# A change to a kernel

A Trainium2 kernel in raw Bass. Each change is traced through the code before it is run; then its result is given, and at the end why.

## The inputs

From the reference program:

~~~python
D_MODEL = 1024
BATCH = 1
SEQ = 128
DEPTH = 2
DEC_BATCH = 1
DEC_SEQ = 512
PAST_LEN = 128
GRID_W = 64
N_BRANCH = 4
BR_W = 512
H_A = 4
DK_A = 128
DV_A = 128
CHUNK = 64
CONV_K = 3
HY_BANDS = 16
HY_EMB = 1 + 2 * HY_BANDS
HY_FF = 64
H_C = 4
DH_C = 128
WIN_R = 8
WIN_C = 16
H_D = 4
DQK_D = 64
DV_D = 128
Q_BLOCK = 128
ROPE_BASE = 10000.0
EPS = 1e-6
N_A = 4 * BR_W + 4 * H_A
N_B = 4 * BR_W
N_C = 4 * BR_W
N_D = 4 * BR_W
N_IN = N_A + N_B + N_C + N_D
kernel_name = 'hybrid_prefix_diffusion_trunk_step'
~~~

The reference program's inputs, by name, type and shape:

~~~text
x_prompt: float32 [1, 128, 1024]
x_sample: float32 [1, 512, 1024]
state_gdn: float32 [1, 2, 2, 4, 128, 128]
cache_nat_kv: float32 [1, 2, 2, 4, 128, 128]
cache_diff_kv: float32 [1, 2, 2, 4, 128, 128]
c: float32 [1, 1024]
c_ctx: float32 [1024]
w_mod: float32 [2, 1024, 3072]
b_mod: float32 [2, 3072]
g_pre: float32 [2, 1024]
g_post: float32 [2, 1024]
w_in: float32 [2, 1024, 8208]
gdn_conv: float32 [2, 3, 1536]
gdn_a_log: float32 [2, 2, 4]
gdn_dt_bias: float32 [2, 2, 4]
gdn_norm: float32 [2, 128]
hy_conv: float32 [2, 3, 1536]
hy_w1: float32 [2, 33, 64]
hy_b1: float32 [2, 64]
hy_w2: float32 [2, 64, 64]
hy_b2: float32 [2, 64]
hy_w3: float32 [2, 64, 1024]
hy_b3: float32 [2, 1024]
hy_decay: float32 [2, 1024]
hy_skip: float32 [2, 2, 512]
nat_rpb: float32 [2, 4, 15, 31]
diff_lam: float32 [2, 4, 64]
diff_norm: float32 [2, 128]
w_branch: float32 [2, 4, 512, 1024]
w_merge: float32 [2, 1024, 4096]
b_merge: float32 [2, 4096]
w_out: float32 [2, 1024, 1024]
~~~

## The kernel

This version passes the check below. Parts that the changes do not touch are left out, as marked.

~~~python
import concourse.bass as bass
from concourse import mybir
from contextlib import ExitStack
import math
import numpy as np
DEPTH, D, NT, SAMPLE, PROMPT = 2, 1024, 640, 512, 128
HALF = NT // 2
TILES, KT, HEADS, W = 5, 8, 4, 128
GRID_W, WIN_R, WIN_C = 64, 8, 16
BANDS, HY_EMB, HY_FF = 16, 33, 64
EPS = 1e-6
LEVELS = 7
SP1 = NT + 1
CONV_TILE = [0, 128, 256, 384, 513]
BIAS_W = 14 * GRID_W
RING, SPLITS = 2, 2
MOD_RING = 4
UNIT, MERGE_BLOCKS = 4, 12
MOD_BLOCKS, BRANCH_BLOCKS, OUT_BLOCKS = 24, HEADS * UNIT + MERGE_BLOCKS, 8
BRANCH_PROJ = HEADS * UNIT + 8
SPLIT_BLOCKS = 4 * BRANCH_BLOCKS + OUT_BLOCKS
# ... lines 22 to 26 left out
def program(nc, I, O):
    f32, f32r, u8 = mybir.dt.float32, mybir.dt.float32r, mybir.dt.uint8
    ALU, ACT, AX = mybir.AluOpType, mybir.ActivationFunctionType, mybir.AxisListType
    ctx = ExitStack()
    with ctx:
        def sb(name, shape, dt=f32):
            return ctx.enter_context(nc.sbuf_tensor(name, [shape[0], int(np.prod(shape[1:]))], dt))
# ... lines 34 to 40 left out
        h_hi_v, h_lo_v = view(h_hi, KT, NT), view(h_lo, KT, NT)
# ... lines 42 to 49 left out
        tmp640 = sb("tmp640", [128, NT])
# ... lines 51 to 55 left out
        swap = sb("swap", [128, 128])
        dist = sb("dist", [128, TILES])
        neg_half = sb("neg_half", [128, 16])
# ... lines 59 to 68 left out
        lam_s = sb("lam_s", [128, 8])
# ... lines 70 to 78 left out
        stat = sb("stat", [128, 64])
        AREA = 16800
        area = sb("area", [128, AREA])
        class Area:
            def __init__(self, at=0):
                self.at = at
            def take(self, *dims):
                n = int(np.prod(dims))
                v = view(area, *dims, at=self.at)
                self.at += n
                assert self.at <= AREA, self.at
                return v
        psum_a = [ctx.enter_context(nc.psum_tensor(f"proj{i}", [128, 1024], f32)) for i in range(2)]
        M = ctx.enter_context(nc.psum_tensor("mix", [128, 2048], f32))
# ... lines 93 to 100 left out
            def at(self, layer, n):
                return layer * (self.per * self.step) + n * self.step + self.first
        def held(eng):
            eng.sem_inc(passed[eng.engine.name], 1)
        def per_unit(name, k=1, step=1, first=0):
            return Signal(name, HEADS * k, step=step, first=first)
        raw_in = [Signal(f"raw_in{s}", MOD_BLOCKS // MOD_RING + (SPLIT_BLOCKS // RING if s < RING else 0), step=16)
                  for s in range(MOD_RING)]
        hi_ready = Signal("weight_hi_ready", SPLIT_BLOCKS, first=RING)
        lo_ready = Signal("weight_lo_ready", SPLIT_BLOCKS, first=RING)
        block_done = Signal("block_done", SPLIT_BLOCKS, first=SPLITS)
        proj_taken = Signal("proj_taken", 4 * BRANCH_PROJ + OUT_BLOCKS, first=2)
# ... lines 113 to 117 left out
        rope_in = [Signal(f"rope_in{i}", 1, step=16) for i in range(2)]
# ... lines 119 to 152 left out
        A_s_out, A_stored = per_unit("A_s_out", step=16), per_unit("A_stored")
        A_o, A_ot, A_y = per_unit("A_o"), per_unit("A_ot"), per_unit("A_y")
        B_const = [Signal(f"B_const{i}", 1, step=16) for i in range(4)]
        B_conv = per_unit("B_conv", 3)
        B_win, B_filt_mm, B_filt = per_unit("B_win"), per_unit("B_filt_mm"), per_unit("B_filt")
        B_h_mm, B_h = per_unit("B_h_mm"), per_unit("B_h")
        B_tr, B_vt, B_u, B_y0, B_inv = (per_unit(n, 2) for n in ("B_tr", "B_vt", "B_u", "B_yf", "B_inv"))
        B_z1, B_y = per_unit("B_z1"), per_unit("B_y")
        def attention(n, dma, once, each):
            return {**{k: per_unit(f"{n}_{k}", step=16) for k in dma}, **{k: per_unit(f"{n}_{k}") for k in once},
# ... lines 163 to 171 stand in the diff
        gate_diag, gate_mm, gate_bc = Signal("gate_diag", 1), Signal("gate_mm", 1), Signal("gate_bc", 1)
        y_sq, y_rn, x_new = Signal("y_sq", 1), Signal("y_rn", 1), Signal("x_new", 1)
        x_back = Signal("x_back", 1, step=16)
        x_reload = Signal("x_reload", 1, step=16)
        x_out = Signal("x_out", 0, step=16)
        pre = Area()
        x_tm = pre.take(TILES, D)
        x_n_v = pre.take(TILES, D)
# ... lines 180 to 183 left out
        end = Area(TILES * D)
# ... lines 185 to 199 left out
        X = a.take(2, TILES, 128)
# ... lines 201 to 203 left out
        S = a.take(2, 128)
# ... lines 205 to 219 left out
        bo = Area(B_over)
        vt_b, Yf, z1 = bo.take(TILES, 128), bo.take(8, 128), bo.take(NT)
        t1, t2 = view(tmp640, 4, 128), view(gate_sg_t, 4, 128)
        c_ = Area()
        qT, kT, vT, gT = c_.take(NT), c_.take(NT), c_.take(NT), c_.take(NT)
        v_t = c_.take(TILES, 128)
        k_p = c_.take(128)
        ctx_k, ctx_v = c_.take(128), c_.take(128)
        bias = c_.take(BIAS_W)
# ... lines 229 to 238 stand in the diff
            return v.rearrange("p (b c) -> p b c", b=2)
        def raw_uses(n):
            return n // RING + (MOD_BLOCKS // MOD_RING + 1)
        def base(b):
# ... lines 243 to 249 stand in the diff
        def start(eng):
            eng.wait_ge(started, 1)
        block = ctx.enter_context(nc.Block())
        @block.sync
        def _(sp):
            for s in Signal.all:
                if s.per and s.first:
                    sp.sem_inc(s.sem, s.first)
            sp.drain().then_inc(started, 1)
            start(sp)
            with sp.Fori(0, DEPTH) as layer:
                def load(slot, src):
                    sp.dma_start(raw[:, slot, :, :], src.rearrange("p (k c) -> p k c", k=KT)).then_inc(raw_in[slot].sem, raw_in[slot].step)
# ... lines 263 to 290 left out
        def _(pool):
            P = nc.gpsimd
            start(pool)
            for dst, src in ((ident, I["ident"]), (ones, I["ones"]), (tri_t, I["tri"]), (strict_t, I["strict"]),
                             (level_in, I["level"]), (swap, I["swap"]), (dist, I["dist"]), (small_t, I["small"]),
                             (vecs_t, I["vecs"]), (cond_raw, I["cond"])):
                pool.dma_start(dst[:, :], src).then_inc(consts_in.sem, 16)
            P.memset(neg_half[:, :], -0.5).then_inc(exponent_set.sem, exponent_set.step)
            pool.dma_start(x_tm[:, 0:4, :], I["x_sample"].rearrange("(t p) d -> p t d", p=128)).then_inc(x_in.sem, x_in.step)
            pool.dma_start(x_tm[:, 4, :], I["x_prompt"]).then_inc(x_in.sem, x_in.step)
            pool.dma_start(O["x"][0:SAMPLE, :], I["x_sample"]).then_inc(x_out.sem, 16)
            pool.dma_start(O["x"][SAMPLE:NT, :], I["x_prompt"]).then_inc(x_out.sem, 16)
            pool.wait_ge(x_out.sem, 32)
# ... lines 304 to 313 stand in the diff
                pool.dma_start(hy_w12[0:HY_FF, :], I["w12"][layer, :, :]).then_inc(layer_in2[2].sem, layer_in2[2].step)
                pool.dma_start(feat[:, :], I["feat"]).then_inc(layer_in2[3].sem, layer_in2[3].step)
                power(layer, x_sq, 1, x_rn, 5)
                pool.wait_ge(h_ready.sem, h_ready.at(layer, KT))
                held(pool)
                pool.wait_ge(hid_sin.sem, hid_sin.at(layer, 2))
                held(pool)
                P.memset(pad, 0.0).then_inc(pad_zero.sem, pad_zero.step)
                with pool.Fori(0, HEADS) as h:
# ... lines 323 to 325 left out
                    pool.dma_start(S, I["state"][layer, h, :, :].rearrange("p (a b) -> p a b", a=2)).then_inc(A_s_in.sem, A_s_in.step)
# ... lines 327 to 349 left out
                with pool.Fori(0, HEADS) as h:
                    pool.wait_ge(C["y"].sem, C["y"].at(layer, h))
                    held(pool)
                    pool.dma_start(ctx_k, I["nat_kT"][layer, h, :, :]).then_inc(C["in0"].sem, C["in0"].step)
                    pool.dma_start(ctx_v, I["nat_v"][layer, h, :, :]).then_inc(C["in1"].sem, C["in1"].step)
                    pool.dma_start(bias, I["bias"][layer, h, :, :]).then_inc(C["in2"].sem, C["in2"].step)
                    pool.wait_ge(C["vt"].sem, C["vt"].at(layer, h + 1))
                    held(pool)
                    pool.dma_start(O["nat"][layer, 0, h, :, :], k_p).then_inc(C["kv0"].sem, C["kv0"].step)
                    pool.dma_start(O["nat"][layer, 1, h, :, :], v_t[:, 4, :]).then_inc(C["kv1"].sem, C["kv1"].step)
                    pool.wait_ge(C["kv0"].sem, C["kv0"].at(layer, h + 1))
                    held(pool)
                    pool.wait_ge(C["kv1"].sem, C["kv1"].at(layer, h + 1))
                    held(pool)
                    P.drain().then_inc(C["stored"].sem, C["stored"].step)
                pool.wait_ge(C["y"].sem, C["y"].at(layer, HEADS))
# ... lines 366 to 386 stand in the diff
                power(layer, y_sq, 1, y_rn, 5)
                pool.wait_ge(x_new.sem, x_new.at(layer, 1))
                held(pool)
                pool.dma_start(O["x"].rearrange("(t p) d -> p t d", p=128), x_tm).then_inc(x_back.sem, x_back.step)
                pool.wait_ge(x_back.sem, x_back.at(layer, 1))
                held(pool)
        @block.tensor
        def _(pe):
# ... lines 395 to 397 left out
            def mm(out, l, r, start=True, stop=True):
                return T.matmul(out, l, r, start=start, stop=stop)
            def tr(out, src):
                return T.transpose(out, src, ident[:, :])
            def product(static, act_hi, act_lo, kts, w0, out, part=None):
                s = static % SPLITS
                pairs = ((w_hi, act_hi), (w_hi, act_lo), (w_lo, act_hi))
                for k in part or range(kts):
                    for j, (w, t) in enumerate(pairs):
                        a, z = (k == 0 and j == 0), (k == kts - 1 and j == 2)
                        mm(out[:, 0:HALF], w[:, s, w0 + k, :], t[:, k, 0:HALF], a, z)
                        last = mm(out[:, 512:512 + HALF], w[:, s, w0 + k, :], t[:, k, HALF:NT], a, z)
                return last
            def project(layer, n, p, static, pstatic, parts=None):
# ... lines 412 to 418 left out
                def piece(i):
                    last = product(*args, part=range(i * KT // parts, (i + 1) * KT // parts))
                    if i == parts - 1:
                        last.then_inc(block_done.sem, block_done.step)
                return piece
            with pe.Fori(0, DEPTH) as layer:
# ... lines 425 to 459 left out
                for k in range(KT):
                    cols = slice(16 * k, 16 * k + 16)
# ... lines 462 to 466 left out
                piece = project(layer, 0, 0, 0, 0, 4)
# ... lines 468 to 484 left out
                def unit(b, h, j, parts=None):
                    return project(layer, h * UNIT + (base(b) + j), h * UNIT + (pbase(b) + j), j, j, parts)
                pe.wait_ge(ab_done.sem, ab_done.at(layer, 1))
                held(pe)
                with pe.Fori(0, HEADS) as h:
# ... lines 490 to 498 left out
                    piece = unit(0, h, 4, 4)
# ... lines 500 to 621 left out
                with pe.Fori(0, HEADS) as h:
# ... lines 623 to 628 left out
                    piece = unit(1, h, 3, 2)
# ... lines 630 to 654 left out
                with pe.Fori(0, HEADS) as h:
# ... lines 656 to 661 left out
                    tr(M[:, 1664:1792], kT[:, SAMPLE:NT]).then_inc(C["tr"].sem, C["tr"].step)
                    for i in range(3):
                        pe.wait_ge(C[f"in{i}"].sem, C[f"in{i}"].at(layer, h + 1))
                    def scores(m):
                        if m:
                            pe.wait_ge(C["mx"].sem, C["mx"].at(layer, h * 5 + m))
                        q = qT[:, 128 * m:128 * m + 128]
                        if m < 4:
                            mm(M[:, 0:512], q, kT[:, 0:SAMPLE])
                            mm(M[:, 512:640], q, ctx_k).then_inc(C["s"].sem, C["s"].step)
                        else:
                            mm(M[:, 512:640], q, kT[:, SAMPLE:NT]).then_inc(C["s"].sem, C["s"].step)
                    scores(0)
                    unit(2, h, 3)
                    pe.wait_ge(C["vt"].sem, C["vt"].at(layer, h + 1))
                    for m in range(5):
                        if m < 4:
                            scores(m + 1)
                        if m < 4:
                            if m % 2 == 0:
                                piece = unit(2, h, 4 + m // 2, 2)
                            piece(m % 2)
                        pe.wait_ge(C["pn"].sem, C["pn"].at(layer, h * 5 + (m + 1)))
                        if m:
                            pe.wait_ge(C["pt"].sem, C["pt"].at(layer, h * 5 + m))
                        for t in range(0 if m < 4 else 4, TILES):
                            last = tr(M[:, 1024 + 128 * t:1152 + 128 * t], s_buf[:, m % 2, 128 * t:128 * t + 128])
                        last.then_inc(C["pt_mm"].sem, C["pt_mm"].step)
                    pe.wait_ge(C["pt"].sem, C["pt"].at(layer, h * 5 + 5))
                    pe.wait_ge(C["mx"].sem, C["mx"].at(layer, h * 5 + 5))
                    for t in range(TILES):
# ... lines 693 to 748 stand in the diff
                    if n == 0:
                        pe.wait_ge(merged_step.sem, merged_step.at(layer, 32))
                    if n >= 2:
                        pe.wait_ge(ytm.sem, ytm.at(layer, n - 1))
                    for t in range(TILES):
                        last = tr(M[:, 1024 * (n % 2) + 128 * t:1024 * (n % 2) + 128 * t + 128],
                                  y_cm[:, n % 2, 128 * t:128 * t + 128])
                    last.then_inc(yt_mm.sem, yt_mm.step)
                pe.wait_ge(gate_diag.sem, gate_diag.at(layer, 1))
                pe.wait_ge(proj_taken.sem, proj_taken.at(layer, pbase(4)))
# ... lines 759 to 769 left out
        def _(act):
            A = nc.scalar
# ... lines 772 to 774 left out
            def copy(out, x, scale=1.0):
                return A.activation(out, x, ACT.Copy, scale=scale)
            def split_hi(layer, n, static):
                r, s = static % RING, static % SPLITS
                act.wait_ge(raw_in[r].sem, raw_in[r].at(layer, raw_uses(n)))
                act.wait_ge(block_done.sem, block_done.at(layer, n - SPLITS + 1))
                copy(w_hi[:, s, :, :], raw[:, r, :, :]).then_inc(hi_ready.sem, hi_ready.step)
            def taken(instruction):
                instruction.then_inc(proj_taken.sem, proj_taken.step)
            act.wait_ge(x_in.sem, 2 * x_in.step)
            with act.Fori(0, DEPTH) as layer:
                def rows(g):
# ... lines 787 to 835 left out
                def unit_hi(b, h, j):
                    split_hi(layer, h * UNIT + (base(b) + j), j)
# ... lines 838 to 875 left out
                def merge(b):
                    def pair(i, q, ahead=True):
                        n = i * 6 + (base(b) + HEADS * UNIT + 3 * q)
                        step = i * 4 + (8 * b + 2 * q)
                        for s in range(2):
                            act.wait_ge(block_done.sem, block_done.at(layer, n + s + 1))
                            act.wait_ge(merged_step.sem, merged_step.at(layer, step + s - 1))
                            taken(A.activation(halves(gate_sg[:, s, :]), banks(psum_a[s]), ACT.Sigmoid,
                                               bias=vecs[:, layer, bass.ds(i * 4 + (V_BMERGE + 8 * b + 2 * q + s), 1)]))
# ... lines 885 to 918 left out
                def evacuate(b, X_, h):
                    for j, dst in enumerate((qT, kT, vT)):
                        taken(copy(halves(dst), banks(head_block(b, h, j)), (128.0 if b == 2 else 64.0) ** -0.5 if j == 0 else 1.0))
                    act.wait_ge(X_["tr"].sem, X_["tr"].at(layer, h + 1))
                    act.wait_ge(X_["stored"].sem, X_["stored"].at(layer, h))
                    copy(v_t, M[:, 1024:1664].rearrange("p (t c) -> p t c", t=5))
                    copy(k_p, M[:, 1664:1792]).then_inc(X_["vt"].sem, X_["vt"].step)
                def gate(b, X_, h):
                    p = head_block(b, h, 3)
                    act.wait_ge(X_["y"].sem, X_["y"].at(layer, h))
                    taken(A.activation(halves(gT), banks(p), ACT.Silu))
                with act.Fori(0, HEADS) as h:
                    evacuate(2, C, h)
                    def probs(m):
                        act.wait_ge(C["mx"].sem, C["mx"].at(layer, h * 5 + (m + 1)))
                        cols = slice(0 if m < 4 else SAMPLE, NT)
                        A.activation(s_buf[:, m % 2, cols], s_buf[:, m % 2, cols], ACT.Exp, bias=stat[:, m:m + 1],
                                               accum_out=stat[:, 8 + m:9 + m]).then_inc(C["p"].sem, C["p"].step)
                    probs(0)
                    gate(2, C, h)
                    for m in range(5):
                        if m < 4:
                            probs(m + 1)
                        act.wait_ge(C["pt_mm"].sem, C["pt_mm"].at(layer, h * 5 + (m + 1)))
                        if m < 4:
                            copy(PT[:, :, 128 * m:128 * m + 128], M[:, 1024:1664].rearrange("p (t c) -> p t c", t=5)).then_inc(C["pt"].sem, C["pt"].step)
                        else:
                            copy(PTp, M[:, 1536:1664]).then_inc(C["pt"].sem, C["pt"].step)
                        if m in (1, 3):
# ... lines 948 to 976 stand in the diff
                copy(gate_b[:, 1, :], psum_a[1][:, :]).then_inc(gate_bc.sem, gate_bc.step)
                for n in range(OUT_BLOCKS):
                    act.wait_ge(block_done.sem, block_done.at(layer, base(4) + n + 1))
                    if n >= 2:
                        act.wait_ge(yt_mm.sem, yt_mm.at(layer, n - 1))
                    taken(copy(halves(y_cm[:, n % 2, :]), banks(psum_a[n % 2])))
                    if n < OUT_BLOCKS - 2:
                        split_hi(layer, base(4) + n + 2, n + 2)
                act.wait_ge(ytm.sem, ytm.at(layer, OUT_BLOCKS))
                held(act)
                for t in range(TILES):
                    A.drain()
# ... lines 989 to 991 left out
        def _(dve):
# ... lines 993 to 999 left out
            def mul(out, a_, b_):
                return tt(out, a_, b_, ALU.mult)
            def add(out, a_, b_):
                return tt(out, a_, b_, ALU.add)
            def fence():
                held(dve)
                dve.drain()
            def over(v, *shape):
                return v.to_broadcast([128, *shape])
            def per_tile(cols):
                return over(cols.unsqueeze(2), TILES, 128)
            def all_tiles(mask):
                return over(mask.unsqueeze(1), TILES, 128)
            def split_lo(layer, n, static):
                r, s = static % RING, static % SPLITS
                dve.wait_ge(raw_in[r].sem, raw_in[r].at(layer, raw_uses(n)))
                dve.wait_ge(hi_ready.sem, hi_ready.at(layer, n + 1))
                tt(w_lo[:, s, :, :], raw[:, r, :, :], w_hi[:, s, :, :].bitcast(f32), ALU.subtract).then_inc(lo_ready.sem, lo_ready.step)
            def split_y(h, sig):
                fence()
                V.tensor_copy(y_hi[:, h, :], tmp640[:, :])
                fence()
                tt(y_lo[:, h, :], tmp640[:, :], y_hi[:, h, :].bitcast(f32), ALU.subtract).then_inc(sig.sem, sig.step)
            def unit_lo(layer, b, h, j):
                split_lo(layer, h * UNIT + (base(b) + j), j)
            def rms(layer, tile, sq, ss, rn, n_ss, done):
                mul(sq, tile, tile)
                fence()
                V.tensor_reduce(stat[:, 0:5], sq, AX.X, ALU.add)
                fence()
                V.tensor_scalar(stat[:, 0:5], stat[:, 0:5], 1.0 / 128, EPS, ALU.mult, ALU.add).then_inc(ss.sem, ss.step)
                dve.wait_ge(rn.sem, rn.at(layer, n_ss))
                mul(tile, tile, per_tile(stat[:, 0:5])).then_inc(done.sem, done.step)
            with dve.Fori(0, DEPTH) as layer:
# ... lines 1034 to 1310 left out
                with dve.Fori(0, HEADS) as h:
# ... lines 1312 to 1316 left out
                            dve.wait_ge(C["pt_mm"].sem, C["pt_mm"].at(layer, h * 5 + (m - 1)))
# ... lines 1318 to 1322 left out
                        V.tensor_reduce(stat[:, m:m + 1], s if m < 4 else s[:, SAMPLE:NT], AX.X, ALU.max, negate=True).then_inc(C["mx"].sem, C["mx"].step)
                    logits(0)
                    unit_lo(layer, 2, h, 5)
                    for m in range(5):
# ... lines 1327 to 1329 left out
                        V.reciprocal(stat[:, 16 + m:17 + m], stat[:, 8 + m:9 + m])
                        fence()
                        cols = slice(0 if m < 4 else SAMPLE, NT)
                        V.tensor_scalar(s_buf[:, m % 2, cols], s_buf[:, m % 2, cols], stat[:, 16 + m:17 + m], None, ALU.mult).then_inc(C["pn"].sem, C["pn"].step)
                        if m in (2, 4):
                            unit_lo(layer, 2, h, 5 + m // 2)
                    dve.wait_ge(C["pv"].sem, C["pv"].at(layer, h + 1))
                    fence()
# ... lines 1338 to 1390 stand in the diff
                for n in range(OUT_BLOCKS):
                    if n < OUT_BLOCKS - 2:
                        split_lo(layer, base(4) + n + 2, n + 2)
                    dve.wait_ge(yt_mm.sem, yt_mm.at(layer, n + 1))
                    V.tensor_copy(y_tm[:, :, 128 * n:128 * n + 128],
                                         M[:, 1024 * (n % 2):1024 * (n % 2) + NT].rearrange("p (t c) -> p t c", t=5)).then_inc(ytm.sem, ytm.step)
                dve.wait_ge(y_ss.sem, y_ss.at(layer, 1))
                V.tensor_scalar(stat[:, 0:5], stat[:, 0:5], 1.0 / D, EPS, ALU.mult, ALU.add).then_inc(y_sq.sem, y_sq.step)
# ... lines 1399 to 1405 left out
def layouts(x):
    f = lambda n: np.ascontiguousarray(np.asarray(x[n]))
    A = np.ascontiguousarray
# ... lines 1409 to 1419 left out
    rows = lambda v: np.broadcast_to(v.reshape(1, DEPTH, -1), (128, DEPTH, v.size // DEPTH))
# ... lines 1421 to 1436 left out
    nat, diff = f("cache_nat_kv")[0], f("cache_diff_kv")[0]
# ... lines 1438 to 1444 left out
    bias = np.concatenate([half(1), half(0)], 2)
# ... lines 1446 to 1499 left out
def kernel(**inputs):
# ... lines 1501 to 1505 left out
    I = {k[3:]: nc.dram_tensor(k, v.shape, mybir.dt.from_np(v.dtype), kind="ExternalInput").ap() for k, v in arrays.items()}
    f32 = mybir.dt.float32
    shapes = {"x": (NT, D), "state": (DEPTH, HEADS, 128, 256), "nat": (DEPTH, 2, HEADS, 128, 128), "diff": (DEPTH, 2, HEADS, 128, 128)}
    O = {k: nc.dram_tensor(f"out_{k}", s, f32, kind="ExternalOutput").ap() for k, s in shapes.items()}
# ... lines 1510 to 1514 left out
~~~

## The check

Each version is built for the chip and then run in the instruction-level simulator with its race detector on. The run must end, and the outputs must be finite and agree with the reference within bounds. A version can fail by a data race, a semaphore race, a deadlock, NaN or inf, wrong values, a read of memory that it has not written, or a refusal by the build. The simulator fills memory that was never written with NaN and refuses most reads of bytes that still belong to an earlier tile.

## Change 1, to the kernel above

~~~diff
--- before.py
+++ after.py
@@ -163,9 +163,10 @@
                     **{k: per_unit(f"{n}_{k}", 5) for k in each}}
         C = attention("C", ("in0", "in1", "in2", "kv0", "kv1"), ("tr", "vt", "pv", "y", "stored"),
                       ("s", "mx", "p", "pn", "pt_mm", "pt"))
-        Dd = attention("D", ("in0", "in1", "kv0", "kv1"), ("tr", "vt", "rope", "ss", "rn", "on", "ot", "y", "stored"),
+        Dd = attention("D", ("in0", "in1", "kv0", "kv1"), ("tr", "vt", "rope", "ss", "rn", "on", "ot", "ox", "y", "stored"),
                        ("s", "p", "pn", "pt_mm", "pt", "pv", "o"))
         Dd["mx"] = per_unit("D_mx", 10)
+        Dd["sw"] = per_unit("D_sw", 4, step=16)
         br_mm, merged_step = Signal("branch_mm", 16), Signal("merged_step", 32, first=2)
         m_split = Signal("merged_split", KT)
         yt_mm, ytm = Signal("y_t", OUT_BLOCKS), Signal("y_tm", OUT_BLOCKS)
@@ -229,10 +230,16 @@
         s_buf = c_.take(4, NT)
         PT = c_.take(TILES, 512)
         PTp = c_.take(128)
-        d_o = c_.take(TILES, 128)
-        d_sq = c_.take(NT)
-        cosT, sinT = c_.take(512), c_.take(512)
-        rope_tmp = c_.take(512)
+        d_ = Area()
+        D_qk, D_g, D_v = ([d_.take(*dims) for _ in range(2)] for dims in ((2, NT), (NT,), (TILES + 1, 128)))
+        D_ck, D_cv = ([d_.take(128) for _ in range(2)] for _ in range(2))
+        D_vT, D_sw = d_.take(NT), d_.take(2, 512)
+        D_p = d_.take(2, 2, NT)
+        D_PT = d_.take(TILES + 1, 128)
+        d_o = d_.take(TILES, 128)
+        d_sq = d_.take(NT)
+        cosT, sinT = d_.take(512), d_.take(512)
+        D_STAT = 56
         def banks(p, at=0):
             return p[:, at:at + 1024].rearrange("p (b c) -> p b c", b=2)[:, :, 0:HALF]
         def halves(v):
@@ -243,7 +250,10 @@
             return b * BRANCH_BLOCKS
         def pbase(b):
             return b * BRANCH_PROJ
-        D_scores = (psum_a[1][:, 0:NT], M[:, 1024:1024 + NT])
+        D_scores = (M[:, 0:NT], M[:, 1024:1024 + NT])
+        D_six = M[:, :].rearrange("p (b c) -> p b c", b=2)[:, :, NT:1024]
+        D_tile = [M[:, x:x + 128] for x in (640, 768, 896, 1664, 1792, 1920)]
+        D_pv = D_tile[TILES]
         AB_AT, GC_AT = 1664, 1792
         N_CONST = 10 * 16
         started = ctx.enter_context(nc.semaphore("started"))
@@ -304,10 +314,10 @@
             pool.wait_ge(consts_in.sem, N_CONST)
             pool.wait_ge(level_cast.sem, 1)
             pool.wait_ge(exponent_set.sem, 1)
-            def power(layer, start_sig, n_wait, done_sig, cols):
+            def power(layer, start_sig, n_wait, done_sig, cols, at=0):
                 pool.wait_ge(start_sig.sem, start_sig.at(layer, n_wait))
                 held(pool)
-                P.tensor_tensor(stat[:, 0:cols], stat[:, 0:cols], neg_half[:, 0:cols], ALU.pow).then_inc(done_sig.sem, done_sig.step)
+                P.tensor_tensor(stat[:, at:at + cols], stat[:, at:at + cols], neg_half[:, 0:cols], ALU.pow).then_inc(done_sig.sem, done_sig.step)
             with pool.Fori(0, DEPTH) as layer:
                 pool.dma_start(lam_in[:, :], I["lam"][layer, :, :].to_broadcast([128, 256])).then_inc(layer_in2[0].sem, layer_in2[0].step)
                 pool.dma_start(ab_w[:, :], I["ab_w"][layer, :, :]).then_inc(layer_in2[1].sem, layer_in2[1].step)
@@ -366,21 +376,35 @@
                 held(pool)
                 pool.dma_start(cosT, I["cos"]).then_inc(rope_in[0].sem, rope_in[0].step)
                 pool.dma_start(sinT, I["sin"]).then_inc(rope_in[1].sem, rope_in[1].step)
-                with pool.Fori(0, HEADS) as h:
-                    pool.wait_ge(Dd["y"].sem, Dd["y"].at(layer, h))
+                def D_context(h):
+                    pool.wait_ge(Dd["y"].sem, Dd["y"].at(layer, max(h - 1, 0)))
                     held(pool)
-                    pool.dma_start(ctx_k, I["diff_kT"][layer, h, :, :]).then_inc(Dd["in0"].sem, Dd["in0"].step)
-                    pool.dma_start(ctx_v, I["diff_v"][layer, h, :, :]).then_inc(Dd["in1"].sem, Dd["in1"].step)
+                    pool.dma_start(D_ck[h % 2], I["diff_kT"][layer, h, :, :]).then_inc(Dd["in0"].sem, Dd["in0"].step)
+                    pool.dma_start(D_cv[h % 2], I["diff_v"][layer, h, :, :]).then_inc(Dd["in1"].sem, Dd["in1"].step)
+                def D_swap(h):
+                    pool.wait_ge(proj_taken.sem, proj_taken.at(layer, h * UNIT + (pbase(3) + 2)))
+                    held(pool)
+                    pool.wait_ge(Dd["rope"].sem, Dd["rope"].at(layer, h))
+                    held(pool)
+                    for r in range(4):
+                        pool.dma_start(D_sw[32 * r:32 * r + 32], D_qk[h % 2][32 * (r ^ 1):32 * (r ^ 1) + 32, :, 0:SAMPLE]).then_inc(Dd["sw"].sem, Dd["sw"].step)
+                D_context(0)
+                D_swap(0)
+                for h in range(HEADS):
                     pool.wait_ge(Dd["vt"].sem, Dd["vt"].at(layer, h + 1))
                     held(pool)
-                    pool.dma_start(O["diff"][layer, 0, h, :, :], k_p).then_inc(Dd["kv0"].sem, Dd["kv0"].step)
-                    pool.dma_start(O["diff"][layer, 1, h, :, :], v_t[:, 4, :]).then_inc(Dd["kv1"].sem, Dd["kv1"].step)
+                    pool.dma_start(O["diff"][layer, 0, h, :, :], D_v[h % 2][:, TILES, :]).then_inc(Dd["kv0"].sem, Dd["kv0"].step)
+                    pool.dma_start(O["diff"][layer, 1, h, :, :], D_v[h % 2][:, 4, :]).then_inc(Dd["kv1"].sem, Dd["kv1"].step)
+                    if h < HEADS - 1:
+                        D_context(h + 1)
                     pool.wait_ge(Dd["kv0"].sem, Dd["kv0"].at(layer, h + 1))
                     held(pool)
                     pool.wait_ge(Dd["kv1"].sem, Dd["kv1"].at(layer, h + 1))
                     held(pool)
                     P.drain().then_inc(Dd["stored"].sem, Dd["stored"].step)
-                    power(layer, Dd["ss"], h + 1, Dd["rn"], 5)
+                    if h < HEADS - 1:
+                        D_swap(h + 1)
+                    power(layer, Dd["ss"], h + 1, Dd["rn"], 5, D_STAT)
                 pool.wait_ge(Dd["y"].sem, Dd["y"].at(layer, HEADS))
                 held(pool)
                 pool.dma_start(x_tm, O["x"].rearrange("(t p) d -> p t d", p=128)).then_inc(x_reload.sem, x_reload.step)
@@ -693,56 +717,116 @@
                         mm(M[:, 0:512], v_t[:, t, :] if t < 4 else ctx_v, PT[:, t, :], t == 0, t == 4)
                     mm(M[:, 512:640], v_t[:, 4, :], PTp).then_inc(C["pv"].sem, C["pv"].step)
                 merge(2, C["y"])
-                with pe.Fori(0, HEADS) as h:
-                    unit(3, h, 2)
-                    pe.wait_ge(Dd["y"].sem, Dd["y"].at(layer, h))
-                    pe.wait_ge(merged_step.sem, merged_step.at(layer, 24))
+                def eighths(b, u0, first, end):
+                    for e in range(first, end):
+                        u, i = u0 + e // KT, e % KT
+                        n, p = base(b) + u, pbase(b) + u
+                        if i == 0:
+                            pe.wait_ge(hi_ready.sem, hi_ready.at(layer, n + 1))
+                            pe.wait_ge(lo_ready.sem, lo_ready.at(layer, n + 1))
+                            pe.wait_ge(proj_taken.sem, proj_taken.at(layer, p - 1))
+                        last = product(u, h_hi_v, h_lo_v, KT, 0, psum_a[u % 2], part=(i,))
+                        if i == KT - 1:
+                            last.then_inc(block_done.sem, block_done.step)
+                def D_values(h):
                     pe.wait_ge(proj_taken.sem, proj_taken.at(layer, h * UNIT + (pbase(3) + 3)))
-                    mm(M[:, 0:512], swap[:, :], qT[:, 0:SAMPLE])
-                    mm(M[:, 512:1024], swap[:, :], kT[:, 0:SAMPLE])
+                    if h:
+                        pe.wait_ge(Dd["o"].sem, Dd["o"].at(layer, h * 5))
+                        pe.wait_ge(Dd["p"].sem, Dd["p"].at(layer, h * 5 + 1))
                     for t in range(TILES):
-                        tr(M[:, 1024 + 128 * t:1152 + 128 * t], vT[:, 128 * t:128 * t + 128])
-                    tr(M[:, 1664:1792], kT[:, SAMPLE:NT]).then_inc(Dd["tr"].sem, Dd["tr"].step)
-                    for i in range(2):
-                        pe.wait_ge(Dd[f"in{i}"].sem, Dd[f"in{i}"].at(layer, h + 1))
-                    unit(3, h, 3)
-                    pe.wait_ge(proj_taken.sem, proj_taken.at(layer, h * UNIT + (pbase(3) + 4)))
-                    pe.wait_ge(Dd["rope"].sem, Dd["rope"].at(layer, h + 1))
-                    pe.wait_ge(Dd["vt"].sem, Dd["vt"].at(layer, h + 1))
-                    def scores(m):
-                        if m:
-                            pe.wait_ge(Dd["p"].sem, Dd["p"].at(layer, h * 5 + m))
-                        for i in range(2):
-                            rows = slice(64 * i, 64 * i + 64)
-                            q = qT[rows, 128 * m:128 * m + 128]
+                        tr(D_tile[t], D_vT[:, 128 * t:128 * t + 128])
+                    tr(D_pv, D_qk[h % 2][:, 1, SAMPLE:NT]).then_inc(Dd["tr"].sem, Dd["tr"].step)
+                def D_score(h, m):
+                    i = h * 5 + m
+                    if m == 0:
+                        pe.wait_ge(Dd["rope"].sem, Dd["rope"].at(layer, h + 1))
+                        pe.wait_ge(Dd["in0"].sem, Dd["in0"].at(layer, h + 1))
+                    if i:
+                        pe.wait_ge(Dd["p"].sem, Dd["p"].at(layer, i))
+                    if i >= 2:
+                        pe.wait_ge(Dd["o"].sem, Dd["o"].at(layer, i - 1))
+                    if m == 1:
+                        pe.wait_ge(Dd["vt"].sem, Dd["vt"].at(layer, h + 1))
+                    for j in range(2):
+                        rows = slice(64 * j, 64 * j + 64)
+                        q, k = D_qk[h % 2][rows, 0, 128 * m:128 * m + 128], D_qk[h % 2][rows, 1, :]
+                        if m < 4:
+                            mm(D_scores[j][:, 0:SAMPLE], q, k[:, 0:SAMPLE])
+                        last = mm(D_scores[j][:, SAMPLE:NT], q, D_ck[h % 2][rows, :] if m < 4 else k[:, SAMPLE:NT])
+                    last.then_inc(Dd["s"].sem, Dd["s"].step)
+                def D_turn(h, m):
+                    i = h * 5 + m
+                    pe.wait_ge(Dd["pn"].sem, Dd["pn"].at(layer, i + 1))
+                    if m < 4:
+                        pe.wait_ge(Dd["p"].sem, Dd["p"].at(layer, i + 2))
+                    if m == 0 and h:
+                        pe.wait_ge(Dd["ox"].sem, Dd["ox"].at(layer, h))
+                    if m == 0:
+                        pe.wait_ge(Dd["vt"].sem, Dd["vt"].at(layer, h + 1))
+                    for t in range(0 if m < 4 else 4, TILES):
+                        last = tr(D_tile[t], D_p[:, i % 2, 0, 128 * t:128 * t + 128])
+                    last.then_inc(Dd["pt_mm"].sem, Dd["pt_mm"].step)
+                def D_mix(h, m):
+                    i = h * 5 + m
+                    if m == 0:
+                        pe.wait_ge(Dd["in1"].sem, Dd["in1"].at(layer, h + 1))
+                    if m:
+                        pe.wait_ge(Dd["o"].sem, Dd["o"].at(layer, i))
+                    pe.wait_ge(Dd["pt"].sem, Dd["pt"].at(layer, i + 1))
+                    first = 0 if m < 4 else 4
+                    for t in range(first, TILES):
+                        v = D_cv[h % 2] if (t == 4 and m < 4) else D_v[h % 2][:, t, :]
+                        last = mm(D_pv, D_PT[:, t, :], v, t == first, t == 4)
+                    last.then_inc(Dd["pv"].sem, Dd["pv"].step)
+                def D_out(h):
+                    pe.wait_ge(Dd["on"].sem, Dd["on"].at(layer, h + 1))
+                    if h < HEADS - 1:
+                        pe.wait_ge(Dd["p"].sem, Dd["p"].at(layer, h * 5 + 7))
+                    for t in range(TILES):
+                        last = tr(D_tile[t], d_o[:, t, :])
+                    last.then_inc(Dd["ot"].sem, Dd["ot"].step)
+                unit(3, 0, 2)
+                unit(3, 0, 3)
+                pe.wait_ge(merged_step.sem, merged_step.at(layer, 24))
+                D_values(0)
+                D_score(0, 0)
+                for h in range(HEADS):
+                    last_head = h == HEADS - 1
+                    def fill(first, end):
+                        eighths(3, 4 * h + 4, first, end)
+                    D_score(h, 1)
+                    fill(0, 3)
+                    if h:
+                        D_out(h - 1)
+                    fill(3, 5)
+                    D_turn(h, 0)
+                    fill(5, 7)
+                    D_mix(h, 0)
+                    fill(7, 8)
+                    for m in range(1, 5):
+                        if m < 4:
+                            D_score(h, m + 1)
+                        elif not last_head:
+                            D_score(h + 1, 0)
+                        at = 6 + 2 * m if last_head else 2 + 6 * m
+                        if not last_head:
+                            fill(at, at + 3)
+                            D_turn(h, m)
+                            fill(at + 3, at + 5 if m < 4 else at + 4)
+                            D_mix(h, m)
+                            fill(at + 5 if m < 4 else at + 4, at + 6 if m < 4 else at + 5)
+                        else:
+                            fill(at, at + 1)
+                            D_turn(h, m)
                             if m < 4:
-                                mm(D_scores[i][:, 0:SAMPLE], q, kT[rows, 0:SAMPLE])
-                            last = mm(D_scores[i][:, SAMPLE:NT], q, ctx_k[rows, :] if m < 4 else kT[rows, SAMPLE:NT])
-                        last.then_inc(Dd["s"].sem, Dd["s"].step)
-                    scores(0)
-                    piece = unit(3, h, 4, 4)
-                    for m in range(5):
-                        if m < 4:
-                            scores(m + 1)
-                            piece(m)
-                        pe.wait_ge(Dd["pn"].sem, Dd["pn"].at(layer, h * 5 + (m + 1)))
-                        if m:
-                            pe.wait_ge(Dd["o"].sem, Dd["o"].at(layer, h * 5 + m))
-                        first = 0 if m < 4 else 4
-                        for t in range(first, TILES):
-                            last = tr(M[:, 128 * t:128 * t + 128], s_buf[:, 2 * (m % 2), 128 * t:128 * t + 128])
-                        last.then_inc(Dd["pt_mm"].sem, Dd["pt_mm"].step)
-                        pe.wait_ge(Dd["pt"].sem, Dd["pt"].at(layer, h * 5 + (m + 1)))
-                        for t in range(first, TILES):
-                            v = ctx_v if (t == 4 and m < 4) else v_t[:, t, :]
-                            last = mm(M[:, NT:NT + 128], PT[:, t, 0:128], v, t == first, t == 4)
-                        last.then_inc(Dd["pv"].sem, Dd["pv"].step)
-                    pe.wait_ge(Dd["p"].sem, Dd["p"].at(layer, h * 5 + 5))
-                    unit(3, h, 5)
-                    pe.wait_ge(Dd["on"].sem, Dd["on"].at(layer, h + 1))
-                    for t in range(TILES):
-                        last = tr(M[:, 128 * t:128 * t + 128], d_o[:, t, :])
-                    last.then_inc(Dd["ot"].sem, Dd["ot"].step)
+                                fill(at + 1, at + 2)
+                            D_mix(h, m)
+                    if last_head:
+                        fill(15, 16)
+                    else:
+                        D_values(h + 1)
+                        fill(31, 32)
+                D_out(HEADS - 1)
                 merge(3, Dd["y"])
                 def back(n):
                     pe.wait_ge(proj_taken.sem, proj_taken.at(layer, pbase(4) + n + 1))
@@ -948,29 +1032,71 @@
                             unit_hi(2, h, 6 + m // 2)
                 merge(2)
                 act.wait_ge(C["stored"].sem, C["stored"].at(layer, HEADS))
-                with act.Fori(0, HEADS) as h:
-                    evacuate(3, Dd, h)
-                    gate(3, Dd, h)
-                    def probs(m):
-                        if m >= 2:
-                            act.wait_ge(Dd["pt_mm"].sem, Dd["pt_mm"].at(layer, h * 5 + (m - 1)))
-                        cols = slice(0 if m < 4 else SAMPLE, NT)
-                        for i in range(2):
-                            act.wait_ge(Dd["mx"].sem, Dd["mx"].at(layer, h * 10 + (2 * m + i + 1)))
-                            last = A.activation(s_buf[:, 2 * (m % 2) + i, cols], D_scores[i][:, cols], ACT.Exp,
-                                                bias=stat[:, 2 * m + i:2 * m + i + 1], accum_out=stat[:, 16 + 2 * m + i:17 + 2 * m + i])
-                        last.then_inc(Dd["p"].sem, Dd["p"].step)
-                    probs(0)
+                def D_hi(u):
+                    split_hi(layer, base(3) + u, u)
+                def D_block(u):
+                    act.wait_ge(block_done.sem, block_done.at(layer, base(3) + u + 1))
+                    return banks(psum_a[u % 2])
+                def D_take(h, j):
+                    p = D_block(h * UNIT + j)
+                    if j < 2:
+                        taken(copy(halves(D_qk[h % 2][:, j, :]), p, 64.0 ** -0.5 if j == 0 else 1.0))
+                    elif j == 2:
+                        taken(copy(halves(D_vT), p))
+                    else:
+                        taken(A.activation(halves(D_g[h % 2]), p, ACT.Silu))
+                def D_values(h):
+                    act.wait_ge(Dd["tr"].sem, Dd["tr"].at(layer, h + 1))
+                    if h >= 2:
+                        act.wait_ge(Dd["stored"].sem, Dd["stored"].at(layer, h - 1))
+                    copy(D_v[h % 2].rearrange("p (b t) c -> p b (t c)", b=2), D_six).then_inc(Dd["vt"].sem, Dd["vt"].step)
+                def D_probs(h, m):
+                    i = h * 5 + m
+                    if i >= 2:
+                        act.wait_ge(Dd["pt_mm"].sem, Dd["pt_mm"].at(layer, i - 1))
+                    cols = slice(0 if m < 4 else SAMPLE, NT)
+                    for j in range(2):
+                        act.wait_ge(Dd["mx"].sem, Dd["mx"].at(layer, 2 * i + j + 1))
+                        last = A.activation(D_p[:, i % 2, j, cols], D_scores[j][:, cols], ACT.Exp,
+                                            bias=stat[:, 2 * m + j:2 * m + j + 1], accum_out=stat[:, 16 + 2 * m + j:17 + 2 * m + j])
+                    last.then_inc(Dd["p"].sem, Dd["p"].step)
+                def D_turned(h, m):
+                    i = h * 5 + m
+                    act.wait_ge(Dd["pt_mm"].sem, Dd["pt_mm"].at(layer, i + 1))
+                    if i:
+                        act.wait_ge(Dd["pv"].sem, Dd["pv"].at(layer, i))
+                    if m < 4:
+                        copy(D_PT.rearrange("p (b t) c -> p b (t c)", b=2), D_six).then_inc(Dd["pt"].sem, Dd["pt"].step)
+                    else:
+                        copy(D_PT[:, 4, :], D_tile[4]).then_inc(Dd["pt"].sem, Dd["pt"].step)
+                for j in range(4):
+                    D_take(0, j)
+                    if j >= 2:
+                        D_hi(j + 2)
+                D_values(0)
+                D_probs(0, 0)
+                for h in range(HEADS):
+                    last_head = h == HEADS - 1
                     for m in range(5):
-                        act.wait_ge(Dd["pt_mm"].sem, Dd["pt_mm"].at(layer, h * 5 + (m + 1)))
-                        if m:
-                            act.wait_ge(Dd["pv"].sem, Dd["pv"].at(layer, h * 5 + m))
-                        f = 0 if m < 4 else 4
-                        copy(PT[:, f:TILES, 0:128], M[:, 128 * f:NT].rearrange("p (t c) -> p t c", c=128)).then_inc(Dd["pt"].sem, Dd["pt"].step)
                         if m < 4:
-                            probs(m + 1)
-                    unit_hi(3, h, 6)
-                    unit_hi(3, h, 7)
+                            D_probs(h, m + 1)
+                        elif not last_head:
+                            D_probs(h + 1, 0)
+                        D_turned(h, m)
+                        if last_head and m == 0:
+                            D_block(16)
+                            D_hi(18)
+                        if not last_head and m in (0, 2, 3):
+                            j = max(m - 1, 0)
+                            D_take(h + 1, j)
+                            D_hi(4 * h + 6 + j)
+                    if last_head:
+                        D_block(17)
+                        D_hi(19)
+                    else:
+                        D_values(h + 1)
+                        D_take(h + 1, 3)
+                        D_hi(4 * h + 9)
                 merge(3)
                 act.wait_ge(gate_mm.sem, gate_mm.at(layer, 1))
                 copy(gate_b[:, 0, :], psum_a[0][:, :])
@@ -1338,53 +1464,80 @@
                     mul(tmp640[:, :], M[:, 0:NT], gT)
                     split_y(h, C["y"])
                 merge(2)
-                with dve.Fori(0, HEADS) as h:
-                    unit_lo(layer, 3, h, 4)
-                    dve.wait_ge(rope_in[0].sem, rope_in[0].at(layer, 1))
-                    dve.wait_ge(rope_in[1].sem, rope_in[1].at(layer, 1))
-                    dve.wait_ge(Dd["tr"].sem, Dd["tr"].at(layer, h + 1))
-                    for i, x_ in enumerate((qT, kT)):
-                        mul(rope_tmp, M[:, 512 * i:512 * i + 512], sinT)
-                        mul(x_[:, 0:SAMPLE], x_[:, 0:SAMPLE], cosT)
-                        fence()
-                        last = add(x_[:, 0:SAMPLE], x_[:, 0:SAMPLE], rope_tmp)
-                        if i == 0:
-                            fence()
-                    last.then_inc(Dd["rope"].sem, Dd["rope"].step)
-                    unit_lo(layer, 3, h, 5)
-                    def maxima(m):
-                        dve.wait_ge(Dd["s"].sem, Dd["s"].at(layer, h * 5 + (m + 1)))
-                        first = 0 if m < 4 else SAMPLE
-                        for i in range(2):
-                            V.tensor_reduce(stat[:, 2 * m + i:2 * m + i + 1], D_scores[i][:, first:NT], AX.X, ALU.max,
-                                            negate=True).then_inc(Dd["mx"].sem, Dd["mx"].step)
-                    def weigh(m):
-                        dve.wait_ge(Dd["pv"].sem, Dd["pv"].at(layer, h * 5 + (m + 1)))
-                        V.tensor_scalar(d_o[:, m, :], M[:, NT:NT + 128], stat[:, 32 + 2 * m:33 + 2 * m], None, ALU.mult).then_inc(Dd["o"].sem, Dd["o"].step)
-                    maxima(0)
+                def D_lo(u):
+                    split_lo(layer, base(3) + u, u)
+                def D_rope(h):
+                    dve.wait_ge(Dd["sw"].sem, Dd["sw"].at(layer, 4 * h + 4))
+                    qk = D_qk[h % 2][:, :, 0:SAMPLE]
+                    mul(D_sw, D_sw, over(sinT.unsqueeze(1), 2, SAMPLE))
+                    mul(qk, qk, over(cosT.unsqueeze(1), 2, SAMPLE))
+                    fence()
+                    add(qk, qk, D_sw).then_inc(Dd["rope"].sem, Dd["rope"].step)
+                def D_max(h, m):
+                    i = h * 5 + m
+                    dve.wait_ge(Dd["s"].sem, Dd["s"].at(layer, i + 1))
+                    first = 0 if m < 4 else SAMPLE
+                    for j in range(2):
+                        V.tensor_reduce(stat[:, 2 * m + j:2 * m + j + 1], D_scores[j][:, first:NT], AX.X, ALU.max,
+                                        negate=True).then_inc(Dd["mx"].sem, Dd["mx"].step)
+                def D_combine(h, m):
+                    i = h * 5 + m
+                    dve.wait_ge(Dd["p"].sem, Dd["p"].at(layer, i + 1))
+                    first = 0 if m < 4 else SAMPLE
+                    sums, rec = stat[:, 16 + 2 * m:18 + 2 * m], stat[:, 32 + 2 * m:34 + 2 * m]
+                    p0, p1 = (D_p[:, i % 2, j, first:NT] for j in range(2))
+                    V.reciprocal(rec, sums)
+                    fence()
+                    V.scalar_tensor_tensor(stat[:, 48 + m:49 + m], sums[:, 0:1], rec[:, 1:2], lam_s[:, 4:5], ALU.mult, ALU.mult)
+                    fence()
+                    V.scalar_tensor_tensor(p0, p1, stat[:, 48 + m:49 + m], p0, ALU.mult, ALU.add).then_inc(Dd["pn"].sem, Dd["pn"].step)
+                def D_weigh(h, m):
+                    i = h * 5 + m
+                    dve.wait_ge(Dd["pv"].sem, Dd["pv"].at(layer, i + 1))
+                    V.tensor_scalar(d_o[:, m, :], D_pv, stat[:, 32 + 2 * m:33 + 2 * m], None, ALU.mult).then_inc(Dd["o"].sem, Dd["o"].step)
+                def D_out(h):
+                    dve.wait_ge(Dd["ot"].sem, Dd["ot"].at(layer, h + 1))
+                    fence()
+                    for c, at in ((slice(0, 384), 640), (slice(384, NT), 1664)):
+                        last = V.scalar_tensor_tensor(tmp640[:, c], M[:, at:at + c.stop - c.start], lam_s[:, 5:6], D_g[h % 2][:, c], ALU.mult, ALU.mult)
+                    last.then_inc(Dd["ox"].sem, Dd["ox"].step)
+                    split_y(h, Dd["y"])
+                for i in range(2):
+                    dve.wait_ge(rope_in[i].sem, rope_in[i].at(layer, 1))
+                D_rope(0)
+                D_max(0, 0)
+                for h in range(HEADS):
+                    last_head = h == HEADS - 1
                     for m in range(5):
-                        dve.wait_ge(Dd["p"].sem, Dd["p"].at(layer, h * 5 + (m + 1)))
-                        first = 0 if m < 4 else SAMPLE
-                        sums, rec = stat[:, 16 + 2 * m:18 + 2 * m], stat[:, 32 + 2 * m:34 + 2 * m]
-                        p0, p1 = s_buf[:, 2 * (m % 2), first:NT], s_buf[:, 2 * (m % 2) + 1, first:NT]
-                        V.reciprocal(rec, sums)
-                        fence()
-                        V.scalar_tensor_tensor(stat[:, 48 + m:49 + m], sums[:, 0:1], rec[:, 1:2], lam_s[:, 4:5], ALU.mult, ALU.mult)
-                        fence()
-                        V.scalar_tensor_tensor(p0, p1, stat[:, 48 + m:49 + m], p0, ALU.mult, ALU.add).then_inc(Dd["pn"].sem, Dd["pn"].step)
+                        if m or not h:
+                            D_combine(h, m)
                         if m:
-                            weigh(m - 1)
+                            D_weigh(h, m - 1)
+                        if m < (3 if last_head else 4):
+                            D_lo(4 * h + 4 + m)
                         if m < 4:
-                            maxima(m + 1)
-                    weigh(4)
-                    fence()
-                    rms(layer, d_o, d_sq.rearrange("p (t c) -> p t c", t=5), Dd["ss"], Dd["rn"], h + 1, Dd["on"])
-                    unit_lo(layer, 3, h, 6)
-                    dve.wait_ge(Dd["ot"].sem, Dd["ot"].at(layer, h + 1))
-                    fence()
-                    V.scalar_tensor_tensor(tmp640[:, :], M[:, 0:NT], lam_s[:, 5:6], gT, ALU.mult, ALU.mult)
-                    split_y(h, Dd["y"])
-                    unit_lo(layer, 3, h, 7)
+                            D_max(h, m + 1)
+                        elif not last_head:
+                            D_max(h + 1, 0)
+                        if m == 0 and h:
+                            D_out(h - 1)
+                        if m == 3 and not last_head:
+                            D_rope(h + 1)
+                    D_weigh(h, 4)
+                    fence()
+                    ss = stat[:, D_STAT:D_STAT + 5]
+                    sq = d_sq.rearrange("p (t c) -> p t c", t=5)
+                    mul(sq, d_o, d_o)
+                    fence()
+                    V.tensor_reduce(ss, sq, AX.X, ALU.add)
+                    fence()
+                    V.tensor_scalar(ss, ss, 1.0 / 128, EPS, ALU.mult, ALU.add).then_inc(Dd["ss"].sem, Dd["ss"].step)
+                    if not last_head:
+                        D_combine(h + 1, 0)
+                    dve.wait_ge(Dd["rn"].sem, Dd["rn"].at(layer, h + 1))
+                    mul(d_o, d_o, per_tile(ss)).then_inc(Dd["on"].sem, Dd["on"].step)
+                D_lo(19)
+                D_out(HEADS - 1)
                 mul(diag, over(ident[:, :].unsqueeze(1), 16, 128),
                     over(gate_post_t[:, :].unsqueeze(2), 16, 128)).then_inc(gate_diag.sem, gate_diag.step)
                 merge(3)
~~~

### Trace

1. The hunks, in order.
 - Signals: `Dd` gains `ox` (4 per layer) and `sw` (`per_unit("D_sw", 4, step=16)`, 16 per layer, increments of 16).
 - Buffers: `d_ = Area()` re-carves `area` from column 0 for branch D. D_qk, D_g, D_v, D_ck and D_cv are doubled by head parity.
 - PSUM: `D_scores` moves to M columns 0:640 and 1024:1664; `D_six` is 640:1024 and 1664:2048 in six 128-column tiles; `D_pv` is the sixth.
 - Pool: `power` gains `at`; the head loop is unrolled, with `D_context` and `D_swap` (SBUF-to-SBUF DMAs replace the swap matmul).
 - PE, ACT and DVE: the D loops become software-pipelined over heads.

2. Space. `d_` takes D_qk 2×1280=2560, D_g 1280, D_v 2×768=1536, D_ck and D_cv 512, D_vT 640, D_sw 1024, D_p 2560, D_PT 768, d_o 640, d_sq 640, cosT and sinT 1024: 13184 columns, under 16800. cosT now starts at 12160. The `c_` total shrinks. It fits.

3. Does D overwrite C's live data? Pool loads cosT after `C["y"].at(layer, HEADS)`, so DVE is past C's last gate product. ACT waits `C["stored"]` for HEADS before `D_take(0,0)`; D_qk[0] covers columns 0:1280, which is C's qT and kT. ACT's `merge(2)` precedes and waits block_done of merge blocks, the later of which PE issues after C's y, so C's readers are done. D_ck and D_cv loads come after C y. Closed.

4. The x path. `x_tm` is columns 0:5120 and its reload waits `Dd["y"]` at HEADS. Y for head 3 follows `D_out(3)`, the last reader of D_g. Kv stores of head 3 were waited on by Pool. PE's D reads precede y(3). Closed.

5. `D_swap` copies rows 32r from rows 32(r^1), shape [32,2,512]. The partition is dim 0 and the others step inside the row, legal for a DMA. Does I["sin"] carry the sign? `swap` could hold a signed permutation: rotate-half with DQK 64 as a pair (x1,x2) of 32 gives −x2, x1, with the minus either in `swap` or in `sin`. The lines that build `swap` and `sin` are left out and the diff leaves them untouched, so this is undecided; nothing printed shows a fault, and the permutation 32r to 32(r^1) fits two 64-row groups.

6. Swap ordering. Pool waits proj_taken at h*4+pbase(3)+2, meaning q and k taken. With first=2, `at(n)` is n+2 past the sem's offset, so n takes are needed; ACT takes are in unit order. `rope` at h guards D_sw. For h=0, `rope.at(layer,0)` is all earlier layers. `Dd["sw"]` waits 4h+4 increments of 16, each swap batch being issued only after rope h, hence after the previous batch was waited on: no two batches are in flight on the semaphore at once. Closed.

7. K prompt columns. The rope rewrites only 0:512 of D_qk. `D_values` transposes columns 512:640 of k; no conflict. D_qk[h%2] is refilled for head h+1 by `D_take(h+1,0)` at m=0 of head h, into parity (h+1)%2, last read by head h-1's scores and transposes. ACT has run `D_probs(h,0)`, which follows mx for i=5h, and DVE mx follows s for 5h, issued on PE after head h-1's last score. Closed. Pool's swap reads of h-1 ended before rope(h-1).

8. Static slots. `eighths` uses product(u,...): slot u%2, psum_a[u%2]. It waits proj_taken p-1 = takes through u-2, freeing bank u%2. Head h fills start at u=4h+4. Heads 0..2 use 32 eighths each, u=4..15; head 3 uses u=16..17 (16 eighths). Units 18 and 19 are merge blocks, so `D_lo(19)` and `D_hi(19)` preload. Start: units 0..3, with 0 and 1 issued earlier or in merge(2). `unit(3,0,2)` and `(3,0,3)` match.

9. Fill counts, head<3: (0,3),(3,5),(5,7),(7,8); m=1 at=8: 8-11, 11-13, 13-14; m=2 14-20; m=3 20-26; m=4 26-29, 29-30, 30-31; then 31-32. Head 3: 0-8; m=1 at=8: 8-9,9-10; m=2 10-12; m=3 12-14; m=4 at=14: 14-15; then 15-16. Complete.

10. ACT splits: D_hi(4),(5) in the opening; head h: m=0 D_hi(4h+6), m=2 j=1 D_hi(4h+7), m=3 j=2 D_hi(4h+8), end D_hi(4h+9). Head 2 ends at 17; head 3: 18, 19. Order is complete. DVE: head h gives D_lo(4h+4..4h+7); head 3 gives 16,17,18, then 19.

11. Deadlock test, head 0. PE: D_score(0,0), D_score(0,1) needs p(1), which is D_probs(0,0), and vt. fill 0-3 needs hi(4), lo(4), proj_taken for u=2. DVE after D_max(0,0): D_combine(0,0) needs p1; D_lo(4) needs hi(4). D_max(0,1). D_turn(0,0) needs pn1 and p(2)=D_probs(0,1), from mx of s2. Good. Fill 5-8 ends unit 4. D_mix needs pt1, ACT D_turned(0,0). Then ACT D_take(1,0) waits unit 4 done, which arrives at fill(7,8); D_hi(6) waits raw and block_done 4. PE: D_score(0,2) needs p2, o(1): DVE m=1: D_combine(0,1) needs p2, D_weigh(0,0) needs pv1. fine. fill 8-11 is unit 5: lo(5) comes after weigh(0,0). D_turn(0,1) needs p3, ACT D_probs(0,2) after D_hi(6): fine.
 m=2: fill 14,15 end unit 5; 16-20 start unit 6: hi(6) yes, lo(6) at DVE m=2, proj_taken of unit 4 yes. D_turn(0,2) sits after fill 14-17 and unit 6 needs lo(6): DVE m=2 D_combine p3, D_weigh(0,1) pv2, both earlier. D_turned(0,2), D_take(1,1) needs unit 5. m=3: 20-24 unit 6, 24-25 unit 7: hi(7) from m=2, lo(7) in DVE m=3, proj_taken unit 5. D_turn(0,3) after fill 20-23 needs p5 = D_probs(0,4), ACT m=3. Fine. ACT then D_take(1,2) needs unit 6 done: yes at fill 23.

12. m=4, head 0. PE D_score(1,0) needs rope(2 counts), in0, p(5), o(4). DVE m=3 ends with D_max(0,4) and D_rope(1), which needs swap(1): Pool needs vt(1), y at 0, kv, rope(1), two takes. Good. D_combine(0,4) needs p5. DVE m=4 D_max(1,0) needs s6. ACT D_probs(1,0) needs mx; then D_turned(0,4). PE D_turn(0,4) needs pn5. D_mix(0,4). Then D_values(1): proj_taken through unit 6 (D_take(1,2) at ACT m=3), o(5), p(6). ACT D_values(1) waits tr; D_take(1,3) waits unit 7, fill 31. No cycle. Pool's power after D_swap(1) needs ss(1). Before that D_swap(1)'s takes are satisfied.

13. Tile overlap: D_values(1) writes D_six; D_turned(0,4) read D_tile[4], ordered by pt5 in D_mix. D_score(1,1) waits vt. D_out(0) writes D_tile 0..4 after `on`(1) and p(7): DVE order is weigh, ss, D_combine(1,0) needing p6, rn, on. p7 = D_probs(1,1), needs s7, D_max(1,1) on DVE in m=0 of head 1, which is after `on`. Good. D_tile of values read by vt, waited at score(1,1).

14.  D_turn at m=4. The row `if m < 4: pe.wait_ge(Dd["p"].sem, Dd["p"].at(layer, i + 2))` holds the transposes until ACT has read scores m+1. Bytes do not need it: D_tile[4] is 1792:1920 and D_scores[1] ends at 1664. Banks do: bank 3 is 1536:2048 and contains both. For heads 0 to 2, m=4 skips this wait, although PE has just issued D_score(h+1,0). What else orders D_turn(0,4) after the readers of D_score(1,0)? `pn` 5 comes from D_combine(0,4), which on DVE precedes D_weigh(0,3) and D_max(1,0). fill(26,29) is unit 7, eighths 2 to 4, with waits only at i==0 (e=24), so none. Thus PE may write 1792:1920 while DVE's D_max(1,0) reads 1024:1664, or while ACT's D_probs(1,0) reads the same columns. The first tie is only later: D_mix(0,4) waits pt 5, from D_turned(0,4), behind D_probs(1,0). The Trainium skill's PSUM page states that a TensorE write and a VectorE or ScalarE read in one bank and quadrant collide even at disjoint columns. This one stays open.

15. The other bank shares. D_score(i) waits o(i-1), so D_weigh(i-2) is out of bank 3. D_values(h) waits p(5h+1). D_out(h) waits p(5h+7) unless it is the last head. D_turn(h,0) waits ox. D_max for j=1 uses banks 2 and 3 while ACT's exp for j=0 uses 0 and 1. All are closed, and they show the same discipline that m=4 lacks.

16. Remaining SBUF reuse. D_p waits pt_mm(i-1); D_PT waits pv(i); D_v waits stored(h-1); D_cv waits y(h-1). d_o: D_weigh(1,0) needs pv 6, whose D_turn waited ox 1, after PE read d_o. stat uses 0:10, 16:26, 32:42, 48:53, 56:61 of 64; rec for head h+1 is rewritten by D_combine(h+1,0) after D_weigh(h,4) on DVE. `neg_half[:, 0:5]` is legal. Closed.

17. Forecast. Deadlock, space and SBUF reuse close. The unsettled item is step 14: an unordered same-bank access by PE against DVE and ACT at each of the first three head boundaries, so a bank conflict is the expected first failure.

Verdict before the run: it fails with a data race (chance of passing: 36 in 100).

### Result

The version failed with a data race.

~~~text
PsumBankConflict: PSUM bank conflict (core 0): Activation READ(mix) and the earlier PE WRITE(mix) both use PSUM bank 5, partitions 0-31, and nothing orders them: the earlier instruction is PE instruction #6284 and engine Activation is only synchronized with PE instructions through #6282.
Prior Instruction I-4851 :  PE Matmult out=[dt.float32@mix_set+512:[[2048, 128], [1, 128]]] in=[dt.float32@area_set+5376:[[16800, 64], [1, 128]], dt.float32@area_set:[[16800, 64], [1, 128]]] start_tensor_calc=True stop_tensor_calc=True tile_size=(64, 128) tile_position=(0, 0) 
Current Instruction I-8557 : ACT Activation wait:S[D_tr]>=R[Activation_tmp_8554] out=[dt.float32@area_set+3840:[[16800, 128], [1, 768]]] in=[dt.float32@mix_set+640:[[2048, 128], [1024, 2], [1, 384]], 0, 1, 0] func=ActivationFunctionType.Copy  update:S[D_vt]++1
~~~

## Trying a fix

ACT I-8557 is `D_values(0)`, reading `D_six` after `tr`. PE I-4851 (#6284) is `D_score(0, 0)` writing columns 512:640; ACT knows PE only through #6282. Both touch the bank of M columns 512:1024, reported as bank 5. PE issues `D_values(0)` then `D_score(0, 0)`, but the change waits `vt` only `if m == 1`. Head 0 needs it at m 0; later heads score before `D_values`, so they keep m 1. Same slip in `D_turn` at m 4: heads 0 to 2 need p of the next scores (step 14), head 3 needs `o` of `D_weigh(3, 3)`. The early `D_context` also lets the next in0 or in1 increments precede PE's wait at `D_score(0, 0)` or `D_mix(h, 0)`; Pool likely must first wait for the previous ones.

~~~diff
--- before.py
+++ after.py
@@ -378,4 +378,8 @@
                 pool.dma_start(sinT, I["sin"]).then_inc(rope_in[1].sem, rope_in[1].step)
                 def D_context(h):
+                    if h:
+                        for i in range(2):
+                            pool.wait_ge(Dd[f"in{i}"].sem, Dd[f"in{i}"].at(layer, h))
+                            held(pool)
                     pool.wait_ge(Dd["y"].sem, Dd["y"].at(layer, max(h - 1, 0)))
                     held(pool)
@@ -746,5 +750,5 @@
                     if i >= 2:
                         pe.wait_ge(Dd["o"].sem, Dd["o"].at(layer, i - 1))
-                    if m == 1:
+                    if m == min(h, 1):
                         pe.wait_ge(Dd["vt"].sem, Dd["vt"].at(layer, h + 1))
                     for j in range(2):
@@ -758,6 +762,8 @@
                     i = h * 5 + m
                     pe.wait_ge(Dd["pn"].sem, Dd["pn"].at(layer, i + 1))
-                    if m < 4:
+                    if i < HEADS * 5 - 1:
                         pe.wait_ge(Dd["p"].sem, Dd["p"].at(layer, i + 2))
+                    else:
+                        pe.wait_ge(Dd["o"].sem, Dd["o"].at(layer, i))
                     if m == 0 and h:
                         pe.wait_ge(Dd["ox"].sem, Dd["ox"].at(layer, h))
~~~

The head 0 scores now follow ACT's copy of the six tiles, and each m 4 transpose follows the readers of its bank. None of the waits closes a cycle: `D_values(0)` on ACT needs only blocks already issued, p of the next scores precedes `D_turned`, and `o` 19 needs `D_mix(3, 3)`. Pool waits on its own earlier loads. The count for p stays within 20. Left-out merge code and the undecided rope sign could still hide a fault, but a pass is more likely. Chance of passing: 77 in 100.

The patched version passed the check.

The pass confirms that the waits together clear the reported conflict; no run tested one alone, and the patched version was not run on a chip. No run reported `D_turn` or the in0 and in1 increments. "must first wait" is too strong: no run showed these waits to be needed, and loading after PE's waits would order the loads too. "needs only blocks already issued" omits `tr` and the raw blocks of `D_hi`. The Pool waits give up overlapping the loads of heads 0 and 1.

## Why change 1 failed

The deciding rule is on the Trainium skill's PSUM page: a TensorE write and a ScalarE read in one bank and quadrant collide even at disjoint columns, and the reader mostly gets wrong data. Before the change, PE waited for `vt` before `scores(0)`, and the first score tile lay in psum_a[1]. A chip would be harmed when the two accesses overlap in time.

The trace in hindsight. The forecast of a data race was right, but for a different pair: step 14 rested it on `D_turn` at m=4, while the message names `D_score(0, 0)` against ACT's value copy.

Step 15 is false: "D_values(h) waits p(5h+1)" sits under `if h:`, so head 0 has no such wait. "All are closed" omits both `D_score(0, 0)` and `D_turn(3, 4)`, which can meet D_weigh(3,3)'s read of `D_pv` in bank 3 of M: `D_score(3, 4)` waits only for o(18), and o(19) was waited for only in `D_mix`.

Step 17 is false in making step 14 the only unsettled item: the failure came before any head boundary.

Step 14's own race follows from the code and was not reported by a run; the patched version removes it by extending the `p` wait to m=4 of heads 0 to 2, and gives the last turn the `o` wait. Step 6 checks the increments of `sw`, but no step does so for in0 and in1. Steps 5 and 8 rest partly on left-out lines.

To carry over. When tiles of several stages come to share a PSUM bank, list each bank's readers and writers on every engine, and check the first and the last trip on their own, since a wait under a condition such as `if h`, `if m == 1` or `if m < 4` can be missing there.
